# A change to a kernel

A Trainium2 kernel in raw Bass. Each change is traced through the code before it is run; then its result is given, and at the end why.

## The inputs

From the reference program:

~~~python
D_MODEL = 1024
BATCH = 1
SEQ = 1024
DEPTH = 1
CHUNK = 64
D_MIX = D_MODEL
SB_HEADS = 8
SB_HEAD_DIM = 64
D_SB = SB_HEADS * SB_HEAD_DIM
CONV_GROUPS = 8
D_CONV = D_MIX - D_SB
CONV_WIDTH = 3
Q_BLOCK = 128
D_IN_PROJ = 3 * D_SB + 3 * D_CONV
PEER_HEADS = 8
N_KEYS = 128
N_EXPERTS = N_KEYS * N_KEYS
D_KEY = 256
D_HALF = D_KEY // 2
TOPK_HALF = 16
TOPK = 16
TOKEN_BLOCK = 128
EPS = 1e-6
kernel_name = "hymba_stickbreak_shortconv_peer_block"
_drawn_inputs = setup_inputs
def setup_inputs(seed: int = 0) -> dict:
    key = jax.random.key(seed)
    ks = jax.random.split(key, 16)
    f32 = jnp.float32
    def gain(k, n):
        return (1.0 + 0.02 * jax.random.normal(k, (DEPTH, n))).astype(f32)
    return {
        "x": jax.random.normal(ks[0], (BATCH, SEQ, D_MODEL), f32),
        "norm1_g": gain(ks[1], D_MODEL),
        "w_in": jax.random.normal(ks[2], (DEPTH, D_MODEL, D_IN_PROJ), f32) * D_MODEL ** -0.5,
        "q_norm_g": gain(ks[3], SB_HEAD_DIM),
        "k_norm_g": gain(ks[4], SB_HEAD_DIM),
        "conv_w": jax.random.normal(ks[5], (DEPTH, CONV_WIDTH, D_CONV), f32) * CONV_WIDTH ** -0.5,
        "sb_out_g": gain(ks[6], D_SB),
        "conv_out_g": gain(ks[7], D_CONV),
        "w_out": jax.random.normal(ks[8], (DEPTH, D_MIX, D_MODEL), f32) * D_MIX ** -0.5,
        "norm2_g": gain(ks[9], D_MODEL),
        "peer_w_q": jax.random.normal(ks[10], (DEPTH, D_MODEL, PEER_HEADS * D_KEY), f32) * D_MODEL ** -0.5,
        "peer_sub_keys": jax.random.normal(ks[11], (DEPTH, 2, N_KEYS, D_HALF), f32) * D_HALF ** -0.5,
        "peer_u": jax.random.normal(ks[12], (DEPTH, N_EXPERTS, D_MODEL), f32) * D_MODEL ** -0.5,
        "peer_v": jax.random.normal(ks[13], (DEPTH, N_EXPERTS, D_MODEL), f32) * 0.5,
    }
def setup_inputs(seed=0):
    import zlib
    import numpy as np
    out = dict(_drawn_inputs(seed))
    spreads = {}
    factors = {'q_norm_g': 11.161,
     'k_norm_g': 15.521,
     'conv_out_g': 2.81,
     'sb_out_g': 5.178,
     'norm2_g': 3.55}
    for name, (base, spread) in spreads.items():
        noise = np.random.default_rng([zlib.crc32(name.encode()), seed]).standard_normal(out[name].shape)
        drawn = base * np.exp(spread * noise) if base else spread * noise
        out[name] = __import__('jax').numpy.asarray(drawn.astype(out[name].dtype))
    for name, factor in factors.items():
        out[name] = (out[name] * factor).astype(out[name].dtype)
    return out
~~~

## The kernel

This version passes the check below. Parts that the changes do not touch are left out, as marked.

~~~python
from contextlib import ExitStack
import concourse.bass as bass
from concourse import mybir
F32 = mybir.dt.float32
U32 = mybir.dt.uint32
I32 = mybir.dt.int32
ALU = mybir.AluOpType
ACT = mybir.ActivationFunctionType
AX_X = mybir.AxisListType.X
P = 128
D = 1024
S = 1024
BLOCKS = S // P
KD = D // P
HEADS = 8
DH = 64
DSB = HEADS * DH
CH = DSB // P
SCALE = DH ** -0.5
PH = 8
TOPK = 16
NKEYS = 128
PICKS = PH * TOPK
HALF = P // 2
PAIRS = PICKS // 2
QUARTERS = 4
QPICKS = PICKS // QUARTERS
SLOTS = 8
W_SLOTS = 3
X_SLOTS = 4
H_SLOTS = 2
G_SLOTS = 4
S_SLOTS = 7
MIX_LAG = 3
PIECES = 48
HELD = 5
EARLY = 32
SPARE = 6
FIRST_HELD = PIECES - HELD
FIRST_ROOM = FIRST_HELD - 6
LOAD_FROM = 8
WARM = 28
EPS = 1e-6
MASKED = -1e30
TAKEN = -3e38
MAGIC = float(0x5F3759DF)
SUPER = (1, 1, 2, 2, 2)
FIRST = [sum(SUPER[:f]) for f in range(len(SUPER))]
WHEN = [(-1, -1, 10), (6, 82, 100), (98, 222, 262), (262, 470, 514), (521, 728, 775)]
RANK_TIME = [0, 2, 4, 7, 9, 11, 14, 15, 17, 20, 25]
RANK_LEAD = 34
H2_AT = {3: 262, 5: 518, 7: 774}
PIECE_K, PIECE_V, PIECE_CONV, PIECE_OUT, PIECE_PEER = 4, 8, 12, 24, 32
C_G1, C_CONV, C_GCV, C_GSB, C_GQ, C_GK, C_G2, C_END = 0, 8, 20, 24, 28, 29, 30, 38
def super_of(b):
    return max(f for f in range(len(SUPER)) if FIRST[f] <= b)
def heads_at_once(b):
    return max(1, min(HEADS, S // (P * (b + 1)) // 2 * 2))
def passes(b):
    return HEADS // heads_at_once(b)
PASS0 = [sum(passes(b) for b in range(b0)) for b0 in range(BLOCKS + 1)]
def home(f, j):
    if j >= FIRST_HELD:
        return "held", j - FIRST_HELD
    if f == 0:
        return ("early", j % (2 * SLOTS)) if j < EARLY else ("stream", 0)
    if f == 1 and j < SPARE:
        return "spare", j
    if j >= FIRST_ROOM:
        kind, room = divmod(j - FIRST_ROOM, 3)
        if f <= room + 1:
            return ("vals", "keys")[kind], room + 1
    return "stream", 0
STREAM = [(f, j) for f in range(len(SUPER)) for j in range(PIECES) if home(f, j)[0] == "stream"]
PLACED = ([(0, j) for j in range(FIRST_HELD, PIECES)] + [(1, j) for j in range(SPARE)]
          + [(1, j) for j in range(FIRST_ROOM, FIRST_HELD)])
def piece_at(n, j):
    if n == 2 and PIECE_OUT <= j < PIECE_PEER:
        return PIECE_OUT + (0, 1, 4, 5, 2, 3, 6, 7)[j - PIECE_OUT]
    return j
def front_steps(f):
    n, blocks = SUPER[f], range(FIRST[f], FIRST[f] + SUPER[f])
    piece = 2.2 * n
    def w(*pieces):
        return [(piece, ("w", j)) for j in pieces]
    def pause(ticks):
        return 0.0, ("pause", ticks)
# ... lines 88 to 133 left out
        for half in range(2):
# ... lines 135 to 137 left out
    main += [(4.0, ("h2_root", blocks[0])), (2.0, ("h2", blocks[0]))]
    main += [(0.0, ("h2_copy", blocks[0]))] if f else []
    lag, peers = (1 if f == 0 else 2), []
    for j in range(PIECES - PIECE_PEER + lag):
        if j < PIECES - PIECE_PEER:
            peers += w(PIECE_PEER + j)
        if f == 0 and j % 4 == 0 and j:
            peers.insert(len(peers) - 1, (0.5, ("part", j - lag)))
            peers.insert(len(peers) - 1, (1.0, ("key_scores", j // 4 - 1)))
        elif j >= lag:
            peers += [(0.5, ("part", j - lag))]
            if (j - lag) % 4 == 3:
                peers += [(1.0, ("key_scores", (j - lag) // 4))]
    if f:
        split = 1 + max(k for k, (_, step) in enumerate(peers) if step == ("key_scores", 0))
        return main + peers[:split], peers[split:]
    ends = [1 + k for k, (_, step) in enumerate(peers) if step[0] == "key_scores"]
    first, early = rank_steps(0, 0), 1 + max(k for k, (_, step) in enumerate(peers) if step == ("w", PIECE_PEER + 10))
    gate = 1 + max(k for k, (_, step) in enumerate(peers) if step == ("w", PIECE_PEER + 9))
    return (main + peers[:ends[0]] + [(0.0, ("h2_copy", 0))] + first[:6] + peers[ends[0]:gate] + first[6:7]
            + peers[gate:early] + first[7:]), peers[early:]
def rank_steps(b, q):
    names = [("rank", 0), ("rank", 1), ("rank", 2), ("combine", 0), ("combine", 1), ("combine", 2), ("gate",),
             ("look_up", 0), ("look_up", 1), ("look_up", 2), ("turn_picks",)]
    return [(1.0, (name, b, q, *part)) for name, *part in names]
# ... lines 163 to 179 left out
        for (_, step), k in zip(rank_steps(b, q), RANK_TIME):
# ... lines 181 to 184 left out
STEPS = timetable()
TICKS = BLOCKS * PICKS
END = TICKS + 2 + MIX_LAG
def scored(b, q):
    f = super_of(b)
    return 4 * FIRST[f] + q * SUPER[f] + (b - FIRST[f]) + 1
def nth(b, q):
    return QUARTERS * b + q + 1
def score_slot(b, q):
    return 3 + q if b % 2 else q % 3
def score_slot_before(b, q):
    if b % 2:
        return nth(b - 2, q) if b > 1 else 0
    if q == 3:
        return nth(b, 0)
    return nth(b - 2, 3 if q == 0 else q) if b else 0
def build(nc, x, wstream, chan, keys, norm2_g, table, out):
    with ExitStack() as ctx:
        def sb(name, shape, dt=F32):
            return ctx.enter_context(nc.sbuf_tensor(name, shape, dt))
        def ps(name, shape):
            return ctx.enter_context(nc.psum_tensor(name, shape, F32))
        def sem(name):
            return ctx.enter_context(nc.semaphore(name))
# ... lines 209 to 215 left out
        hT = sb("hT", [P, KD, 2 * P])
        g2_all = sb("g2_all", [P, D])
        rb = sb("rb", [P, S])
        rc = sb("rc", [P, S])
# ... lines 220 to 227 left out
        scores = sb("scores", [P, S_SLOTS, 512])
# ... lines 229 to 235 left out
        ones = sb("ones", [P, 1])
        chan_sb = sb("chan_sb", [P, C_END])
        iota_f = sb("iota_f", [P, TOPK])
        top_v = sb("top_v", [P, 4, TOPK])
        top_i = sb("top_i", [P, 4, TOPK], U32)
# ... lines 241 to 259 left out
        invh = sb("invh", [P, 2])
        dots = sb("dots", [P, SLOTS])
# ... lines 262 to 268 left out
        pz = ps("pz", [P, S])
        pt = ps("pt", [P, S])
        po = ps("po", [P, 512])
        small = ps("small", [P, 512])
        pick_cols, sum_cols = small[:, 0:64], small[:, 64:66]
        bank_a, bank_b, bank_c, bank_d = pz[:, 0:512], pz[:, 512:1024], pt[:, 0:512], pt[:, 512:1024]
# ... lines 275 to 292 left out
        h_turned = sem("h_turned")
        hT_ready = sem("hT_ready")
# ... lines 295 to 315 left out
        sbT_ready = sem("sbT_ready")
        added = sem("added")
        x_turned = sem("x_turned")
        h2T_ready = sem("h2T_ready")
        h2_squared = sem("h2_squared")
        invh_ready = sem("invh_ready")
        pq_ready = sem("pq_ready")
        s_part = sem("s_part")
        s_ready = sem("s_ready")
        s_ranked = sem("s_ranked")
        idx_ready = sem("idx_ready")
        idx_turned = sem("idx_turned")
        idx_kept = sem("idx_kept")
        sum_kept = sem("sum_kept")
        gate_arg = sem("gate_arg")
        gate_exp = sem("gate_exp")
        h2_ready = sem("h2_ready")
        h2_copied = sem("h2_copied")
        uv_in = [sem(f"uv_in{i}") for i in range(SLOTS)]
# ... lines 335 to 341 left out
        own_v = sem("own_v")
        def wait(eng, s, value):
            if value > 0:
                eng.wait_ge(s, value)
        def grid(ap, n):
            return ap.rearrange("p (a b) -> p a b", a=n)
        def spread(ap, n):
            return ap.unsqueeze(2).to_broadcast([ap.shape[0], ap.shape[1], n])
        def heads_of(b, p):
            m, n = heads_at_once(b), P * (b + 1)
            return [(h, 0 if m == 1 else (h % 2) * 512 + (h % m) // 2 * n) for h in range(p * m, (p + 1) * m)]
        def weights(f, j):
            kind, at = home(f, j)
            if kind == "keys":
                return kT[:, :, 2 * P * at:2 * P * (at + 1)]
            if kind == "vals":
                return vals_sb[:, 2 * at:2 * at + 2, :].rearrange("p t d -> p (t d)")
            if kind == "held":
                return w_held[:, at, :]
            if kind == "early":
                return ring[:, at // 2, at % 2 * 1024:(at % 2 + 1) * 1024]
            if kind == "spare":
                return (scores[:, 3:5, :].rearrange("p s d -> p (s d)"), scores[:, 5:7, :].rearrange("p s d -> p (s d)"),
                        h2r[:, 1, 0, :], h2r[:, 1, 1, :], xs[:, 2, :], xs[:, 3, :])[at]
            return w_ring[:, STREAM.index((f, j)) % W_SLOTS, :]
        def conv_banks(n, c):
            return (po[:], bank_a, bank_b) if n == 2 and c % 2 == 0 else (po[:], bank_c, bank_d)
        def sticks(b, p):
            f = super_of(b)
            return (rb, rc) if SUPER[f] == 1 or (PASS0[b] + p - PASS0[FIRST[f]]) % 2 == 0 else spare
        def span(ap, b):
            m, n = heads_at_once(b), P * (b + 1)
            return ap[:, 0:n] if m == 1 else grid(ap[:], 2)[:, :, 0:m // 2 * n]
        def by_head(ap, b, lo, hi):
            m, n = heads_at_once(b), P * (b + 1)
            if m == 1:
                return ap[:, lo:n + hi]
            return grid(ap[:], 2)[:, :, 0:m // 2 * n].rearrange("p k (a n) -> p k a n", n=n)[:, :, :, lo:n + hi]
        def raw(i):
            return (rd[:], cvT[:].rearrange("p c t -> p (c t)"))[i]
        def place(t):
            b, q, r, i = t // PICKS, t % PICKS // QPICKS, t % QPICKS // 2, t % 2
            return b, q, i, r
        def finish_tick(b):
            return PICKS * (b + 1) + 1
        block = ctx.enter_context(nc.Block())
        @block.sync
        def _(sp):
            def source(f, j):
                here = wstream[piece_at(SUPER[f], j)]
                return here.rearrange("p (c d) -> p c d", c=CH) if home(f, j)[0] == "keys" else here
            def piece(m):
                if m >= W_SLOTS:
                    f, j = STREAM[m - W_SLOTS]
                    sp.wait_ge(piece_done, f * PIECES + j + 1)
                f, j = STREAM[m]
                sp.dma_start(weights(f, j), source(f, j)).then_inc(w_in[m % W_SLOTS], 16)
            def early_piece(j):
                wait(sp, piece_done, j - 2 * SLOTS + 1)
                sp.dma_start(weights(0, j), source(0, j)).then_inc(early_in[j % (2 * SLOTS)], 16)
            def placed_piece(f, j):
                landed = {"held": held_in, "spare": spare_in, "vals": room_in, "keys": room_in}[home(f, j)[0]]
                sp.dma_start(weights(f, j), source(f, j)).then_inc(landed, 16)
            def load_x(b):
                if b >= X_SLOTS:
                    sp.wait_ge(y_out[b % X_SLOTS], 16 * (b // X_SLOTS))
                sp.dma_start(xs[:, b % X_SLOTS, :], x[b * P:(b + 1) * P, :]).then_inc(x_in[b % 2], 16)
            def store(b):
                for half in range(1 + (b == BLOCKS - 1)):
                    cols = slice(512 * half, D if b < BLOCKS - 1 else 512 * half + 512)
                    sp.wait_ge(acc_free, b + 1 + half)
                    sp.dma_start(out[b * P:(b + 1) * P, cols], xs[:, b % X_SLOTS, cols]).then_inc(y_out[b % X_SLOTS], 16)
            def front(f, name, *args):
                if name == "w":
                    j = args[0]
                    if home(f, j)[0] == "stream" and STREAM.index((f, j)) + W_SLOTS < len(STREAM):
                        piece(STREAM.index((f, j)) + W_SLOTS)
                    if f == 0 and j + 2 * SLOTS < EARLY:
                        early_piece(j + 2 * SLOTS)
                    if f == 0 and 0 <= j - LOAD_FROM < len(PLACED):
                        placed_piece(*PLACED[j - LOAD_FROM])
                    if f == 0 and 0 <= j - EARLY + 2 * W_SLOTS < W_SLOTS:
                        piece(j - EARLY + 2 * W_SLOTS)
                    if f == 0 and j == PIECE_PEER:
                        load_x(1)
                    if f == 1 and j == SPARE + 2:
                        sp.wait_ge(piece_done, PIECES + SPARE)
                        for b in range(2, X_SLOTS):
                            load_x(b)
            for b in range(SUPER[0]):
                load_x(b)
            sp.dma_start(chan_sb[:], chan).then_inc(chan_in, 16)
            for j in range(2 * SLOTS):
                early_piece(j)
# ... lines 436 to 448 left out
        def _(pool):
# ... lines 450 to 452 left out
            nc.gpsimd.affine_select(out=ident[:], in_=ident[:], compare_op=ALU.not_equal, fill=1.0, base=0,
                                    pattern=[[-1, P]], channel_multiplier=1).then_inc(ident_set, 1)
            nc.gpsimd.memset(ones[:], 1.0).then_inc(ones_set, 1)
            nc.gpsimd.memset(band[:], 0.0).then_inc(cleared, 1)
            pool.wait_ge(cleared, 2)
# ... lines 458 to 466 left out
            for t in range(TICKS):
# ... lines 468 to 470 left out
                if t % 2 == 0:
                    wait(pool, pair_done, (t - SLOTS) // 2 + 1)
                nc.gpsimd.indirect_dma_start(
                    out=ring[:, t % SLOTS, :], out_offset=None, in_=table,
# ... lines 475 to 477 left out
        def _(pe):
            def turn(dst, src, tiles):
                for t in range(tiles):
                    mm = nc.tensor.transpose(dst[:, t * P:(t + 1) * P], src[:, t * P:(t + 1) * P], ident[:])
                return mm
            def by_rows(w, o, left, k0, first, last):
                for k in range(2):
                    mm = nc.tensor.matmul(o, left(k0 + k), w[:, k * 512:(k + 1) * 512],
                                          start=first and k == 0, stop=last and k == 1)
                return mm
            def by_columns(w, o, n):
                for k in range(KD):
                    left = w[:, k // 2, k % 2 * P:(k % 2 + 1) * P] if len(w.shape) == 3 else w[:, k * P:(k + 1) * P]
                    mm = nc.tensor.matmul(o, left, hT[:, k, 0:n * P],
                                          start=(k == 0), stop=(k == KD - 1))
                return mm
            def key_scores(f, j):
                n, c = SUPER[f], j % 4
                pe.wait_ge(pq_ready, 16 * f + j - PIECE_PEER + 1)
                if c == 0:
                    wait(pe, s_ready, 4 * FIRST[f] + (j - PIECE_PEER) // 4 * n)
                for i in range(n):
                    mm = nc.tensor.matmul((bank_a, bank_b)[i][:, c * P:(c + 1) * P],
                                          pq[:, c * 256 + i * P:c * 256 + (i + 1) * P],
                                          keysT[:, (c % 2) * NKEYS:(c % 2 + 1) * NKEYS], start=True, stop=True)
                mm.then_inc(s_part, 1)
            def product(f, j):
                n, b0 = SUPER[f], FIRST[f]
                kind, at = home(f, j)
                if kind == "stream":
                    m = STREAM.index((f, j))
                    pe.wait_ge(w_in[m % W_SLOTS], 16 * (m // W_SLOTS + 1))
                elif kind == "early":
                    pe.wait_ge(early_in[at], 16 * (j // (2 * SLOTS) + 1))
                elif kind == "held":
                    pe.wait_ge(held_in, 16 * HELD)
                elif kind == "spare":
                    pe.wait_ge(spare_in, 16 * SPARE)
                else:
                    pe.wait_ge(room_in, 16 * (FIRST_HELD - FIRST_ROOM))
                w = weights(f, j)
                if j < PIECE_CONV:
                    if j == 0:
                        pe.wait_ge(hT_ready, b0 + n)
                        wait(pe, s_ready, 4 * b0)
                    if j == PIECE_V and n == 2:
                        pe.wait_ge(q_kept, f + 1)
                    banks = ((bank_a, bank_b), (bank_c, bank_d), (po[:], bank_a))[j // 4]
                    for i in range(n):
                        mm = by_rows(w, banks[i], lambda k: hT[:, k, i * P:(i + 1) * P], 2 * (j % 4),
                                     j % 4 == 0, j % 4 == 3)
                elif j < PIECE_OUT:
                    c, i = (j - PIECE_CONV) // 3, (j - PIECE_CONV) % 3
                    if j == PIECE_CONV:
                        pe.wait_ge(v_kept, b0 + n)
                    if j == (PIECE_CONV + 1 if n == 1 else PIECE_CONV + 4):
                        pe.wait_ge(qkT_ready, 2 * (b0 + n))
                    if n == 1:
                        wait(pe, (xc_kept, u_ready, cv_ready)[i], 4 * f + c)
                    elif i == 0:
                        wait(pe, xc_kept, 4 * f + c)
                    elif c > 1:
                        pe.wait_ge((u_ready, cv_ready)[i - 1], 4 * f + c - 1)
                    mm = by_columns(w, conv_banks(n, c)[i][:, 0:n * P], n)
                elif j < PIECE_PEER:
                    piece = piece_at(n, j) - PIECE_OUT
                    part, half, k = piece // 4, piece % 4 // 2, piece % 2
                    if j == PIECE_OUT:
                        pe.wait_ge(cvT_ready, 4 * (f + 1))
                        pe.wait_ge(beta_ready, PASS0[b0 + n])
                    if part == 1 and half == 0 and k == 0:
                        pe.wait_ge(sbT_ready, b0 + n)
                    if n == 2 and half == 1 and k == 0:
                        pe.wait_ge(added, 4 * b0 + 2 + 2 * part)
                    for i in range(n):
                        o = ((bank_a, bank_b), (bank_c, bank_d))[part][half if n == 1 else i]
                        src = (lambda c: cvT[:, c, i * P:(i + 1) * P], lambda c: qT[:, i, c, :])[part]
                        mm = by_rows(w, o, src, 2 * k, k == 0, k == 1)
                else:
                    if j == PIECE_PEER:
                        pe.wait_ge(h2T_ready, 2 * (b0 + n))
                    wait(pe, pq_ready, 16 * f + j - PIECE_PEER - 2)
                    mm = by_columns(w, (bank_c, bank_d, po[:])[j % 3][:, 0:n * P], n)
                mm.then_inc(piece_done, 1)
            def front(f, name, *args):
                n, b0 = SUPER[f], FIRST[f]
                b = args[0] if args else 0
                i = b - b0
                if name == "h":
                    pe.wait_ge(h_ready, b + 1)
                    wait(pe, hT_ready, b0)
                    if i:
                        wait(pe, s_ready, 4 * b0)
                    turn((pt, pz)[i], (rb, rc)[i], KD).then_inc(h_turned, 1)
                if name == "w":
                    j = args[0]
                    product(f, j)
                if name == "part":
                    key_scores(f, PIECE_PEER + args[0])
                if name == "qk_turn":
                    pe.wait_ge(qk_norm, b + 1)
                    pe.wait_ge(k_kept, f + 1)
                    wait(pe, qkT_ready, 2 * b)
                    turn(pt, (rb, rc)[i], 8).then_inc(qk_turned, 1)
                if name == "conv_sum":
                    pe.wait_ge(cvT_ready, 4 * f + 4)
                    small_bank("sums")
                    for t in range(n):
                        for c in range(CH):
                            mm = nc.tensor.matmul(sum_cols[:, t:t + 1],
                                                  squares[:, c * 256 + t * P:c * 256 + (t + 1) * P], ones[:],
                                                  start=(c == 0), stop=(c == CH - 1))
                    mm.then_inc(cv_ss, 1)
                if name == "scores":
                    p, keys_n = args[1], P * (b + 1)
                    pe.wait_ge(qkT_ready, 2 * b + 2)
                    pe.wait_ge(v_kept, b0 + n)
                    if n == 2:
                        pe.wait_ge(cv_ready, 4 * f + CH - 1)
                    wait(pe, beta_ready, PASS0[b] + p)
                    for half in range(2 if b == 0 else 0):
                        nc.tensor.matmul(grid(pz[:, half * 512:(half + 1) * 512], 4), ident[:],
                                         band[:].unsqueeze(1).to_broadcast([P, 4, P]), start=True, stop=False)
                    for h, o in heads_of(b, p):
# ... lines 602 to 610 left out
                        mm = nc.tensor.matmul(pz[:, o + keys_n - P:o + keys_n], ident[:], band[:],
                                              start=False, stop=True)
                    mm.then_inc(z_psum, 1)
                if name == "turn":
                    p = args[1]
                    pe.wait_ge(a_ready, PASS0[b] + p + 1)
                    wait(pe, aT_ready, PASS0[b] + p)
                    if p == 0:
                        pe.wait_ge(cv_ready, 4 * f + CH)
                    here = sticks(b, p)[0]
                    for h, o in heads_of(b, p):
                        mm = turn(pt[:, o:o + P * (b + 1)], here[:, o:o + P * (b + 1)], b + 1)
                    mm.then_inc(a_turned, 1)
                if name == "values":
                    p = args[1]
                    pe.wait_ge(aT_ready, PASS0[b] + p + 1)
                    if p == 0:
                        wait(pe, sbT_ready, b)
                        pe.wait_ge(cv_ready, 4 * f + 4)
                    for h, o in heads_of(b, p):
# ... lines 631 to 658 left out
            def small_bank(what):
                wait(pe, idx_kept, small_uses["picks"])
                wait(pe, sum_kept, small_uses["sums"])
                small_uses[what] += 1
            def mix(p):
                if p % PAIRS == 0:
                    wait(pe, acc_free, p // PAIRS)
                pe.wait_ge(wmask_ready, p + 1)
                for half in range(2):
                    for i in range(2):
                        slot = (2 * p + i) % SLOTS
                        mm = nc.tensor.matmul(acc[HALF * i:HALF * i + HALF, half * 512:(half + 1) * 512],
                                              wmask[:, slot, :],
                                              ring[:, slot, D + half * 512:D + (half + 1) * 512],
                                              start=(p % PAIRS == 0), stop=(p % PAIRS == PAIRS - 1))
                mm.then_inc(pair_done, 1)
# ... lines 675 to 688 left out
        def _(act):
            copy = ACT.Copy
            def front(f, name, *args):
# ... lines 692 to 709 left out
                if name == "w" and args[0] == PIECE_CONV - 1:
                    act.wait_ge(piece_done, f * PIECES + PIECE_CONV)
                    for t in range(n):
                        nc.scalar.activation(vals_sb[:, b0 + t, :], (po[:], bank_a)[t], copy).then_inc(v_kept, 1)
                if name == "qk_square":
                    act.wait_ge(k_kept, f + 1)
                    nc.scalar.activation((rc, rb)[i][:], raw(i), ACT.Square).then_inc(qk_sq, 1)
                if name == "qk_turn":
                    act.wait_ge(qk_turned, b + 1)
                    nc.scalar.activation(qT[:, i, :, :], grid(bank_c, CH), copy,
                                         scale=chan_sb[:, C_GQ:C_GQ + 1]).then_inc(qkT_ready, 1)
                    nc.scalar.activation(kT[:, :, b * P:(b + 1) * P], grid(bank_d, CH), copy,
                                         scale=chan_sb[:, C_GK:C_GK + 1]).then_inc(qkT_ready, 1)
                if name == "w" and PIECE_CONV <= args[0] < PIECE_OUT and args[0] % 3 == 0:
                    c = (args[0] - PIECE_CONV) // 3
                    act.wait_ge(piece_done, f * PIECES + args[0] + 1)
                    wait(act, u_ready, 4 * f + c)
                    nc.scalar.activation(xc_sb[:, 0:n * P], po[:, 0:n * P], copy).then_inc(xc_kept, 1)
                if name == "conv":
                    c = args[0]
                    act.wait_ge(cv_ready, 4 * f + c + 1)
                    wait(act, s_part, 16 * f)
                    nc.scalar.activation(squares[:, c * 256:c * 256 + n * P], cv_raw[:, 0:n * P], ACT.Square)
                    nc.scalar.activation(cvT[:, c, 0:n * P], cv_raw[:, 0:n * P], copy,
                                         scale=chan_sb[:, C_GCV + c:C_GCV + c + 1]).then_inc(cvT_ready, 1)
                if name == "scores":
                    p = args[1]
                    act.wait_ge(z_psum, PASS0[b] + p + 1)
                    act.wait_ge(qk_turned, b0 + n)
                    first = PASS0[b] + p - (n - 1)
                    wait(act, a_turned, max(first, PASS0[b0]))
                    stay, leave = sticks(b, p)
                    nc.scalar.activation(span(leave, b), span(pz, b), ACT.Sigmoid, scale=-SCALE)
                    nc.scalar.activation(span(stay, b), span(pz, b), ACT.Sigmoid, scale=SCALE).then_inc(beta_ready, 1)
                if name == "turn":
                    p = args[1]
                    act.wait_ge(a_turned, PASS0[b] + p + 1)
                    wait(act, av_done, PASS0[b] + p)
                    if p == 0:
                        act.wait_ge(cv_ss, f + 1)
                    nc.scalar.activation(span(rd, b), span(pt, b), copy).then_inc(aT_ready, 1)
                if name == "sb_turn":
                    act.wait_ge(av_done, PASS0[b + 1])
                    wait(act, sb_summed, b)
                    nc.scalar.activation(sb_sq, po[:], ACT.Square).then_inc(sb_squared, 1)
                if name == "w" and args[0] >= PIECE_PEER:
                    j = args[0] - PIECE_PEER
                    act.wait_ge(piece_done, f * PIECES + args[0] + 1)
                    if j == 0:
                        act.wait_ge(sbT_ready, b0 + n)
                    if j >= 4:
                        act.wait_ge(s_part, 16 * f + j - 3)
                    nc.scalar.activation(pq[:, j % 4 * 256:j % 4 * 256 + n * P],
                                         (bank_c, bank_d, po[:])[args[0] % 3][:, 0:n * P], copy).then_inc(pq_ready, 1)
                if name == "key_scores":
                    q = args[0]
                    act.wait_ge(s_part, 16 * f + 4 * q + 4)
                    for t in range(n):
                        act.wait_ge(invh_ready, f + 1)
                        wait(act, s_ranked, score_slot_before(b0 + t, q))
                        nc.scalar.activation(scores[:, score_slot(b0 + t, q), :], (bank_a, bank_b)[t], copy,
                                             scale=invh[:, t:t + 1]).then_inc(s_ready, 1)
                    if f == 0 and q == 0:
                        nc.scalar.activation(dots[:, 1:2], ones[:], ACT.Exp)
                if name == "h2_square":
                    act.wait_ge(added, 4 * b0 + 4 * n)
                    nc.scalar.activation((rc, rb)[i][:], xs[:, b % X_SLOTS, :], ACT.Square,
                                         accum_out=ssh[:, i:i + 1]).then_inc(h2_squared, 1)
                if name == "h2_copy":
                    act.wait_ge(h2_ready, b + 1)
                    h = h2r[:, b % H_SLOTS, :, :]
                    nc.scalar.activation(h[HALF:P, 0, :], h[0:HALF, 0, :], copy)
                    nc.scalar.activation(h[0:HALF, 1, :], h[HALF:P, 1, :], copy).then_inc(h2_copied, 1)
                if name == "gate":
                    act.wait_ge(gate_arg, nth(b, args[1]))
                    g = turn_src[:, :, TOPK:2 * TOPK]
                    nc.scalar.activation(g, g, ACT.Exp).then_inc(gate_exp, 1)
            def gate_mask(p):
                if 2 * p % QPICKS == 0:
                    b, q, _, _ = place(2 * p)
                    act.wait_ge(idx_kept, nth(b, q))
                for t in (2 * p, 2 * p + 1):
                    b, q, i, r = place(t)
                    a = nc.scalar.activation(gmask[:, t % G_SLOTS, :], stack[:], copy,
                                             scale=gate_t[:, q, i, r:r + 1])
                a.then_inc(gmask_ready, 1)
            def weigh(p):
                lo = 2 * p % SLOTS
                act.wait_ge(dots_done, p + 1)
                nc.scalar.activation(dots[:, lo:lo + 2], dots[:, lo:lo + 2], ACT.Gelu).then_inc(gelu_done, 1)
                act.wait_ge(gmask_ready, p + 1)
                act.wait_ge(gelu_done, p + 1)
                for t in (2 * p, 2 * p + 1):
                    slot = t % SLOTS
                    a = nc.scalar.activation(wmask[:, slot, :], gmask[:, t % G_SLOTS, :], copy,
                                             scale=dots[:, slot:slot + 1])
                a.then_inc(wmask_ready, 1)
# ... lines 807 to 820 left out
        def _(dve):
            V = nc.vector
            count = {"here": 0}
            def step(ins):
                ins.then_inc(own_v, 1)
                count["here"] += 1
            def settle():
                dve.wait_ge(own_v, count["here"])
            def inverse_root(o, sums, n, scale, done=None):
                a, t = rs_a[:, 0:n], rs_t[:, 0:n]
                step(V.tensor_scalar(a, sums, scale, EPS, ALU.mult, ALU.add))
                settle()
                step(V.tensor_scalar(o.bitcast(I32), a.bitcast(I32), 1, None, ALU.logical_shift_right))
                settle()
                step(V.tensor_scalar(o.bitcast(I32), o.bitcast(I32), -1.0, MAGIC, ALU.mult, ALU.add))
                settle()
                for i in range(3):
                    step(V.tensor_tensor(t, o, o, ALU.mult))
                    settle()
                    step(V.scalar_tensor_tensor(t, t, -0.5, a, ALU.mult, ALU.mult))
                    settle()
                    last = V.scalar_tensor_tensor(o, t, 1.5, o, ALU.add, ALU.mult)
                    if i == 2 and done is not None:
                        last.then_inc(done, 1)
                    else:
                        step(last)
                        settle()
            def stick(b, p):
                dve.wait_ge(beta_ready, PASS0[b] + p + 1)
                n = P * (b + 1)
                stay, leave = sticks(b, p)
                for h, o in heads_of(b, p):
                    back = leave[:, o:o + n][:, ::-1]
                    step(V.tensor_tensor_scan(back, back, back, 1.0, ALU.mult, ALU.bypass))
                settle()
                a = by_head(stay, b, 0, -1)
                V.tensor_tensor(a, a, by_head(leave, b, 1, 0), ALU.mult).then_inc(a_ready, 1)
            def rank(b, q, part):
                here = lambda c: scores[:, score_slot(b, q), c * NKEYS:(c + 1) * NKEYS]
                if part == 0:
                    dve.wait_ge(s_ready, scored(b, q))
                if part < 2:
                    mine = (2 * part, 2 * part + 1)
                    for c in mine:
                        step(V.max(top_v[:, c, 0:8], here(c)))
                    settle()
                    for c in mine:
                        step(V.max_index(top_i[:, c, 0:8], top_v[:, c, 0:8], here(c)))
                    settle()
                    for c in mine:
                        step(V.match_replace(here(c), top_v[:, c, 0:8], here(c), TAKEN))
                    return
                settle()
                for c in range(4):
                    step(V.max(top_v[:, c, 8:16], here(c)))
                settle()
                for c in range(4):
                    last = V.max_index(top_i[:, c, 8:16], top_v[:, c, 8:16], here(c))
                    if c < 3:
                        step(last)
                last.then_inc(s_ranked, 1)
            def combine(b, q, part):
                here = lambda c: pairs[:, c * 256:(c + 1) * 256]
                best = lambda c, lo: sum_v[:, c, lo:lo + 8]
                if part < 2:
                    c = part
                    if c == 0:
                        dve.wait_ge(s_ranked, nth(b, q))
                        first = top_v[:, 0:4:2, :].unsqueeze(3).to_broadcast([P, 2, TOPK, TOPK])
                        second = top_v[:, 1:4:2, :].unsqueeze(2).to_broadcast([P, 2, TOPK, TOPK])
                        step(V.tensor_tensor(pairs[:, 0:512].rearrange("p (h i j) -> p h i j", h=2, i=TOPK), first,
                                             second, ALU.add))
                        settle()
                    step(V.max(best(c, 0), here(c)))
                    settle()
                    step(V.max_index(sum_p[:, c, 0:8], best(c, 0), here(c)))
                    settle()
                    step(V.match_replace(here(c), best(c, 0), here(c), TAKEN))
                    return
                settle()
                for c in range(2):
                    step(V.max(best(c, 8), here(c)))
                settle()
                for c in range(2):
                    step(V.max_index(sum_p[:, c, 8:16], best(c, 8), here(c)))
                settle()
            def look_up(b, q, part):
                hot = pairs[:].rearrange("p (c k a) -> p c k a", c=4, k=TOPK)
                if part == 0:
# ... lines 910 to 932 left out
                V.scalar_tensor_tensor(turn_src[:, :, 0:TOPK], sel[:, :, 0, :], float(NKEYS), sel[:, :, 1, :],
                                       ALU.mult, ALU.add).then_inc(idx_ready, 1)
            def front(f, name, *args):
                n, b0 = SUPER[f], FIRST[f]
                b = args[0] if args else 0
                i = b - b0
                if name == "root1":
                    dve.wait_ge(x_squared, b0 + n)
                    inverse_root(inv1[:, 0:n], ss1[:, 0:n], n, 1.0 / D, done=norm1)
                if name == "hT":
                    dve.wait_ge(h_turned, b + 1)
                    V.tensor_tensor(hT[:, :, i * P:(i + 1) * P], grid((pt, pz)[i][:], KD),
                                    spread(chan_sb[:, C_G1:C_G1 + KD], P), ALU.mult).then_inc(hT_ready, 1)
                if name == "qk_root":
                    for t in range(n):
                        dve.wait_ge(qk_sq, b0 + t + 1)
                        step(V.tensor_reduce(ss[:, t * 16:(t + 1) * 16], grid((rc, rb)[t][:], 2 * HEADS), AX_X, ALU.add))
                    settle()
                    inverse_root(invqk[:, 0:n * 16], ss[:, 0:n * 16], n * 16, 1.0 / DH)
                if name == "qk_scale":
                    V.tensor_tensor(grid((rb, rc)[i][:], 2 * HEADS), grid(raw(i), 2 * HEADS),
                                    spread(invqk[:, i * 16:(i + 1) * 16], DH), ALU.mult).then_inc(qk_norm, 1)
                if name == "conv":
                    c, wide = args[0], n * P
# ... lines 957 to 959 left out
                    dve.wait_ge(piece_done, f * PIECES + PIECE_CONV + 3 * c + 2)
                    V.tensor_tensor(uT[:, 2:wide + 2], conv_banks(n, c)[1][:, 0:wide], xc_sb[:, 0:wide], ALU.mult).then_inc(u_ready, 1)
                    dve.wait_ge(u_ready, 4 * f + c + 1)
                    settle()
# ... lines 964 to 970 left out
                    dve.wait_ge(piece_done, f * PIECES + PIECE_CONV + 3 * c + 3)
                    wait(dve, cvT_ready, 4 * f + c)
                    V.tensor_tensor(cv_raw[:, 0:wide], conv_banks(n, c)[2][:, 0:wide], taps[:, 0:wide], ALU.mult).then_inc(cv_ready, 1)
                if name == "conv_sum":
                    dve.wait_ge(cv_ss, f + 1)
# ... lines 976 to 978 left out
                if name == "sb_turn":
                    dve.wait_ge(sb_squared, b + 1)
                    V.tensor_tensor(qT[:, i, :, :], grid(po[:], CH), spread(chan_sb[:, C_GSB:C_GSB + CH], P),
                                    ALU.mult).then_inc(sbT_ready, 1)
                if name == "sb_sum":
                    dve.wait_ge(sb_summed, b + 1)
# ... lines 985 to 1037 left out
            def dot(t):
                b, _, i, _ = place(t)
                if t % PICKS == 0:
                    dve.wait_ge(h2_copied, b + 1)
                dve.wait_ge(uv_in[t % SLOTS], 16 * (t // SLOTS + 1))
                u = ring[:, t % SLOTS, 0:D]
                d = V.tensor_tensor_reduce(u, u, h2r[:, b % H_SLOTS, i, :], 1.0, 0.0, ALU.mult, ALU.add,
                                           dots[:, t % SLOTS:t % SLOTS + 1])
                if i == 1:
                    d.then_inc(dots_done, 1)
            def finish(b):
                dve.wait_ge(pair_done, (b + 1) * PAIRS)
                for half in range(1 + (b == BLOCKS - 1)):
                    cols = slice(512 * half, D if b < BLOCKS - 1 else 512 * half + 512)
                    row = xs[:, b % X_SLOTS, cols]
                    V.tensor_tensor(row, acc[:, cols], row, ALU.add).then_inc(acc_free, 1)
# ... lines 1054 to 1069 left out
def kernel(x, norm1_g, w_in, q_norm_g, k_norm_g, conv_w, sb_out_g, conv_out_g, w_out, norm2_g, peer_w_q,
# ... lines 1071 to 1074 left out
    def by_rows(w):
        n = w.shape[1] // 512
        w = w.reshape(4, 2, P, n, 512).transpose(3, 0, 2, 1, 4)
        return w.reshape(4 * n, P, 1024)
    def by_columns(w):
        n = w.shape[1] // P
        return w.reshape(KD, P, n, P).transpose(2, 1, 0, 3).reshape(n, P, 1024)
    def conv_first(pieces):
        return pieces.reshape(2, 2, 2, P, 1024)[:, ::-1].transpose(1, 0, 2, 3, 4).reshape(8, P, 1024)
# ... lines 1084 to 1087 left out
    part = [a["w_in"][:, i * DSB:(i + 1) * DSB] for i in range(6)]
# ... lines 1089 to 1103 left out
    ins = [nc.dram_tensor(k, v.shape, F32, kind="ExternalInput").ap() for k, v in arrays.items()]
    out = nc.dram_tensor("y_out_dram", (S, D), F32, kind="ExternalOutput").ap()
# ... lines 1106 to 1109 left out
~~~

## The check

Each version is built for the chip and then run in the instruction-level simulator with its race detector on. The run must end, and the outputs must be finite and agree with the reference within bounds. A version can fail by a data race, a semaphore race, a deadlock, NaN or inf, wrong values, a read of memory that it has not written, or a refusal by the build. The simulator fills memory that was never written with NaN and refuses most reads of bytes that still belong to an earlier tile. The race detector takes semaphore waits and drains, with what follows from them, as order. Queue order serves between TensorE's matmuls and transposes, except in the row-tile case below; on another engine it does not order a compute instruction's write after an earlier compute instruction's read, whatever the distance. It also counts as data races, when nothing orders them, two engines on one PSUM bank and 32-partition quadrant, reads included; two matmuls from different row tiles of one tiling mode into one bank and quadrant; and two Pool instructions in which different Q7 cores both read or both write the same 16 partitions, the cores being counted from each operand's start partition. A wait on an engine's compute instruction covers its earlier compute instructions. Most reads of SBUF or PSUM bytes last written under another tensor's name are refused, padding included.

## Change 1, to the kernel above

~~~diff
--- before.py
+++ after.py
@@ -144,6 +144,9 @@
         if f == 0 and j % 4 == 0 and j:
             peers.insert(len(peers) - 1, (0.5, ("part", j - lag)))
             peers.insert(len(peers) - 1, (1.0, ("key_scores", j // 4 - 1)))
+        elif f == 0 and j == 2:
+            peers.insert(len(peers) - 1, (0.5, ("part", j - lag)))
+            peers.insert(len(peers) - 1, (0.0, ("key_scores_half",)))
         elif j >= lag:
             peers += [(0.5, ("part", j - lag))]
             if (j - lag) % 4 == 3:
@@ -322,6 +325,7 @@
         pq_ready = sem("pq_ready")
         s_part = sem("s_part")
         s_ready = sem("s_ready")
+        s_half = sem("s_half")
         s_ranked = sem("s_ranked")
         idx_ready = sem("idx_ready")
         idx_turned = sem("idx_turned")
@@ -485,8 +489,10 @@
                     mm = nc.tensor.matmul(o, left(k0 + k), w[:, k * 512:(k + 1) * 512],
                                           start=first and k == 0, stop=last and k == 1)
                 return mm
-            def by_columns(w, o, n):
+            def by_columns(w, o, n, half_turned=0):
                 for k in range(KD):
+                    if half_turned and k % 4 == 0:
+                        pe.wait_ge(h2T_ready, half_turned + k // 4)
                     left = w[:, k // 2, k % 2 * P:(k % 2 + 1) * P] if len(w.shape) == 3 else w[:, k * P:(k + 1) * P]
                     mm = nc.tensor.matmul(o, left, hT[:, k, 0:n * P],
                                           start=(k == 0), stop=(k == KD - 1))
@@ -497,7 +503,8 @@
                 if c == 0:
                     wait(pe, s_ready, 4 * FIRST[f] + (j - PIECE_PEER) // 4 * n)
                 for i in range(n):
-                    mm = nc.tensor.matmul((bank_a, bank_b)[i][:, c * P:(c + 1) * P],
+                    o = bank_b if f == 0 and j < PIECE_PEER + 4 and c > 1 else (bank_a, bank_b)[i]
+                    mm = nc.tensor.matmul(o[:, c * P:(c + 1) * P],
                                           pq[:, c * 256 + i * P:c * 256 + (i + 1) * P],
                                           keysT[:, (c % 2) * NKEYS:(c % 2 + 1) * NKEYS], start=True, stop=True)
                 mm.then_inc(s_part, 1)
@@ -517,8 +524,9 @@
                     pe.wait_ge(room_in, 16 * (FIRST_HELD - FIRST_ROOM))
                 w = weights(f, j)
                 if j < PIECE_CONV:
+                    if j in (0, 2):
+                        pe.wait_ge(hT_ready, 2 * (b0 + n) - (1 if n == 1 and j == 0 else 0))
                     if j == 0:
-                        pe.wait_ge(hT_ready, b0 + n)
                         wait(pe, s_ready, 4 * b0)
                     if j == PIECE_V and n == 2:
                         pe.wait_ge(q_kept, f + 1)
@@ -554,10 +562,9 @@
                         src = (lambda c: cvT[:, c, i * P:(i + 1) * P], lambda c: qT[:, i, c, :])[part]
                         mm = by_rows(w, o, src, 2 * k, k == 0, k == 1)
                 else:
-                    if j == PIECE_PEER:
-                        pe.wait_ge(h2T_ready, 2 * (b0 + n))
                     wait(pe, pq_ready, 16 * f + j - PIECE_PEER - 2)
-                    mm = by_columns(w, (bank_c, bank_d, po[:])[j % 3][:, 0:n * P], n)
+                    mm = by_columns(w, (bank_c, bank_d, po[:])[j % 3][:, 0:n * P], n,
+                                    2 * (b0 + n) - 1 if j == PIECE_PEER else 0)
                 mm.then_inc(piece_done, 1)
             def front(f, name, *args):
                 n, b0 = SUPER[f], FIRST[f]
@@ -565,10 +572,12 @@
                 i = b - b0
                 if name == "h":
                     pe.wait_ge(h_ready, b + 1)
-                    wait(pe, hT_ready, b0)
+                    wait(pe, hT_ready, 2 * b0)
                     if i:
                         wait(pe, s_ready, 4 * b0)
-                    turn((pt, pz)[i], (rb, rc)[i], KD).then_inc(h_turned, 1)
+                    for half in range(2):
+                        cols = slice(512 * half, 512 * half + 512)
+                        turn((pt, pz)[i][:, cols], (rb, rc)[i][:, cols], KD // 2).then_inc(h_turned, 1)
                 if name == "w":
                     j = args[0]
                     product(f, j)
@@ -761,7 +770,17 @@
                         act.wait_ge(s_part, 16 * f + j - 3)
                     nc.scalar.activation(pq[:, j % 4 * 256:j % 4 * 256 + n * P],
                                          (bank_c, bank_d, po[:])[args[0] % 3][:, 0:n * P], copy).then_inc(pq_ready, 1)
-                if name == "key_scores":
+                if name == "key_scores_half":
+                    act.wait_ge(s_part, 2)
+                    act.wait_ge(invh_ready, 1)
+                    nc.scalar.activation(scores[:, score_slot(0, 0), 0:256], bank_a[:, 0:256], copy,
+                                         scale=invh[:, 0:1]).then_inc(s_half, 1)
+                if f == 0 and name == "key_scores" and args[0] == 0:
+                    act.wait_ge(s_part, 4)
+                    nc.scalar.activation(scores[:, score_slot(0, 0), 256:512], bank_b[:, 256:512], copy,
+                                         scale=invh[:, 0:1]).then_inc(s_ready, 1)
+                    nc.scalar.activation(dots[:, 1:2], ones[:], ACT.Exp)
+                elif name == "key_scores":
                     q = args[0]
                     act.wait_ge(s_part, 16 * f + 4 * q + 4)
                     for t in range(n):
@@ -769,8 +788,6 @@
                         wait(act, s_ranked, score_slot_before(b0 + t, q))
                         nc.scalar.activation(scores[:, score_slot(b0 + t, q), :], (bank_a, bank_b)[t], copy,
                                              scale=invh[:, t:t + 1]).then_inc(s_ready, 1)
-                    if f == 0 and q == 0:
-                        nc.scalar.activation(dots[:, 1:2], ones[:], ACT.Exp)
                 if name == "h2_square":
                     act.wait_ge(added, 4 * b0 + 4 * n)
                     nc.scalar.activation((rc, rb)[i][:], xs[:, b % X_SLOTS, :], ACT.Square,
@@ -857,10 +874,13 @@
                 V.tensor_tensor(a, a, by_head(leave, b, 1, 0), ALU.mult).then_inc(a_ready, 1)
             def rank(b, q, part):
                 here = lambda c: scores[:, score_slot(b, q), c * NKEYS:(c + 1) * NKEYS]
-                if part == 0:
+                first = b == q == 0
+                mine = ((0, 1), (2, 3), () if first else range(4))[part]
+                if part == 0 and first:
+                    dve.wait_ge(s_half, 1)
+                elif part == first:
                     dve.wait_ge(s_ready, scored(b, q))
                 if part < 2:
-                    mine = (2 * part, 2 * part + 1)
                     for c in mine:
                         step(V.max(top_v[:, c, 0:8], here(c)))
                     settle()
@@ -869,16 +889,17 @@
                     settle()
                     for c in mine:
                         step(V.match_replace(here(c), top_v[:, c, 0:8], here(c), TAKEN))
-                    return
-                settle()
-                for c in range(4):
-                    step(V.max(top_v[:, c, 8:16], here(c)))
-                settle()
-                for c in range(4):
-                    last = V.max_index(top_i[:, c, 8:16], top_v[:, c, 8:16], here(c))
-                    if c < 3:
-                        step(last)
-                last.then_inc(s_ranked, 1)
+                if part == 2 or first:
+                    settle()
+                    for c in mine:
+                        step(V.max(top_v[:, c, 8:16], here(c)))
+                    settle()
+                    for c in mine:
+                        last = V.max_index(top_i[:, c, 8:16], top_v[:, c, 8:16], here(c))
+                        if c < 3:
+                            step(last)
+                        else:
+                            last.then_inc(s_ranked, 1)
             def combine(b, q, part):
                 here = lambda c: pairs[:, c * 256:(c + 1) * 256]
                 best = lambda c, lo: sum_v[:, c, lo:lo + 8]
@@ -940,9 +961,12 @@
                     dve.wait_ge(x_squared, b0 + n)
                     inverse_root(inv1[:, 0:n], ss1[:, 0:n], n, 1.0 / D, done=norm1)
                 if name == "hT":
-                    dve.wait_ge(h_turned, b + 1)
-                    V.tensor_tensor(hT[:, :, i * P:(i + 1) * P], grid((pt, pz)[i][:], KD),
-                                    spread(chan_sb[:, C_G1:C_G1 + KD], P), ALU.mult).then_inc(hT_ready, 1)
+                    for half in range(2):
+                        k = slice(4 * half, 4 * half + 4)
+                        dve.wait_ge(h_turned, 2 * b + half + 1)
+                        V.tensor_tensor(hT[:, k, i * P:(i + 1) * P], grid((pt, pz)[i][:, 512 * half:512 * half + 512], 4),
+                                        spread(chan_sb[:, C_G1 + 4 * half:C_G1 + 4 * half + 4], P),
+                                        ALU.mult).then_inc(hT_ready, 1)
                 if name == "qk_root":
                     for t in range(n):
                         dve.wait_ge(qk_sq, b0 + t + 1)
~~~

### Trace

1. Hunks in order.
- `front_steps`: for f = 0, j = 2, `part 1` and a new `("key_scores_half",)` go before `w 34`.
- One semaphore, `s_half`.
- `by_columns`: waits on `h2T_ready` at k = 0 and k = 4 for the first peer piece.
- `key_scores` on PE: f = 0, first quarter, c = 2, 3 go to `bank_b`.
- `product`: `hT_ready` waits at j = 0 and j = 2, with counts doubled.
- `h` on PE: two half turns, `h_turned` twice per block.
- ACT: `key_scores_half` fills `scores` 0:256, then the first `key_scores` fills 256:512; the dummy Exp moves.
- DVE `rank`: block 0, quarter 0 is done in two independent halves.
- DVE `hT`: two halves, `hT_ready` twice per block.

2. Step list for f = 0, lag 1. j = 0 gives w32; j = 1 gives w33, part 0. At j = 2, w34 is appended and both inserts land before it: w33, part 0, part 1, half, w34. j = 3 gives w35, part 2. j = 4 gives part 3, key_scores 0, w36. Each part still appears once. `ends` tests `step[0] == "key_scores"`, so the new name does not shift `ends[0]`; the gate and early splits go by w41 and w42. The placement code in `timetable` is partly left out; a 0.0-cost step already exists as `h2_copy`.

3. Can the reordered steps lock up? PE runs w33, then part 0 (`pq_ready` 1), then part 1 (`pq_ready` 2). ACT gives the second count in its w33 step after `piece_done` 34, which PE has already issued. ACT then waits `s_part` 2 from part 1. PE goes on to w34, which needs `pq_ready` 0, and w35 needs 1. Part 2 needs 3 and part 3 needs 4, from ACT's w34 and w35, both ahead of its `key_scores` 0. The half step also waits `invh_ready` 1. Its increment is in left-out DVE lines; `h2_root` and `h2` are appended to `main` before all peers, so their list position precedes this wait. No cycle appears in the printed lines.

4. Empty arguments: PE and DVE `front` use `b = args[0] if args else 0`. The ACT opening is left out. The new ACT branch itself uses only constants.

5. PSUM in the first score quarter. Parts 0 and 1 write `bank_a` columns 0:128 and 128:256. ACT reads `bank_a[:, 0:256]` after `s_part` 2. PE meanwhile writes `bank_d` (34 % 3 = 1) and `po` (35 % 3 = 2). These are different banks, and the Trainium skill's PSUM page ties collisions to bank and quadrant. The next write of `bank_a` is part 4, which waits `s_ready` 0 + 1·1 = 1. That increment is on the ACT instruction after the half read, and a wait covers earlier instructions of that engine. ACT reads `bank_b` after `s_part` 4. Each score matmul has start and stop set, so clearing written bits of the bank loses no partial sum; data in the other columns stays.

6. Who used `bank_b` before part 2? The output pieces for n = 1 put part 0, half 1 there, and DVE adds it. PE has waited `h2T_ready` 2 at k = 4 of piece 32. The producer is left out, but this full wait formerly guarded part 0 in `bank_a`, and it still precedes every part. The next later write of `bank_b` is in f = 1, after product j = 0 waits `s_ready` 4.

7. First peer piece. f = 0: base 1, so k = 0 waits 1 and k = 4 waits 2. Last f = 4: b0 = 6, n = 2, base 15, then 16. With increments by block then half, 15 covers block 6 and the first half of block 7; with both first halves before both second halves, it also covers k below 4. The matmuls k = 0..3 read only `hT[:, 0:4]`. Could a second-half transpose still be read from the bank being written? The piece writes `po` (32 % 3 = 2). The bank of the x turn and the engines raising `h2T_ready` are in left-out lines, so this remains the main unseen risk. No printed line puts the x turn in `po`.

8. `hT` production. DVE for block b waits `h_turned` 2b + 1, reads the first bank of `pt` or `pz`, then waits 2b + 2 and reads the second. PE writes the second bank during the first read, so the banks differ. Shapes: `grid(512 columns, 4)` is [P, 4, 128], and `spread` of four channels gives [P, 4, 128].

9. `hT` consumers. f = 0: piece 0 waits 1, pieces 0 and 1 read k = 0..3, piece 2 waits 2 and reads k = 4, 5. f = 1: 3 then 4. f = 2 (b0 = 2, n = 2): j = 0 waits 8, all four halves. The last waits 16. For n = 1 the early piece writes `bank_a` while DVE may still read `pt`, a different tensor. `bank_c` is first written at piece 4, after the full wait. For n = 2 block i = 1 is turned in `pz`, whose `bank_a` piece 0 overwrites, and the wait there is full.

10. Other changed counts. The `h` turn waits `2 * b0`, the old meaning. Does DVE overwrite `hT` too early? Its first write follows `h_turned` 2b + 1, raised by a PE transpose behind all earlier `hT` matmuls in the queue; the Trainium skill says MATMULs complete in program order. With n = 1, `rb` is rewritten by DVE in `qk_scale` after its own wait for 2b + 2. `rc` is rewritten after `k_kept`, past piece work that PE issued later than the turns. Other uses of these semaphores in left-out lines cannot be tested.

11. `scores` halves. `score_slot(0, 0)` = 0 and the prior-use count is 0. ACT writes 0:256 and raises `s_half`; rank part 0 waits 1 and touches c = 0, 1, exactly columns 0:256. ACT may write 256:512 meanwhile, which is disjoint. Rank part 1 satisfies `part == first` (1 == True), waits `s_ready` 1 and takes c = 2, 3. For other quarters `first` is False, so `part == first` holds at part 0 and the wait is as before.

12. Rank results. In the first quarter part 0 does max, index, replace, settles, then second max and second index for c = 0, 1; each is stepped because c < 3. Part 1 does the same for c = 2, 3 and c = 3 raises `s_ranked`. Part 2 has `mine` empty and does nothing but settle. For a normal quarter part 2 covers range(4) with one `s_ranked`. The count stays one per quarter, so `nth` holds. In both forms every write-then-read pair has a settle between. `combine` reads `top_v` after `s_ranked`, which covers the earlier maxima.

13. ACT scale and remainder. The first `key_scores` has no `invh_ready` wait, but ACT waited for 1 in the half step. The `elif` keeps quarters 1..3 and f > 0 unchanged, and the Exp on `dots[:, 1:2]` stays in the same place with `ones` as input. `s_half` has one increment and one awaited value. New operands are fp32 PSUM reads on ACT and DVE, within their access rules.

14. Weighing. No printed line yields a fault. The riskiest visible access is PE's part 4 overwriting `bank_a` after the half read, closed by `wait(pe, s_ready, ...)` = 1. Remaining doubt lies in the left-out x turn and any unseen use of the doubled counts. The forecast is that the version passes.

Verdict before the run: it passes the check (chance of passing: 84 in 100).

### Result

The version passed the check. It also gave the right result on a Trainium2 chip.

## Why change 1 passed

A near version failed with a data race:

~~~text
PsumBankConflict: PSUM bank conflict (core 0): PE WRITE(pz) and the earlier DVE READ(pz) both use PSUM bank 3, partitions 0-31, and nothing orders them: the earlier instruction is DVE instruction #663 and engine PE is only synchronized with DVE instructions through #662.
Prior Instruction I-16639 : DVE TensorTensor wait:S[h_turned]>=8 out=[dt.float32@hT_set+1152:[[2048, 128], [256, 4], [1, 128]]] in=[dt.float32@pz_set+512:[[1024, 128], [1, 512]], dt.float32@chan_sb_set+4:[[38, 128], [1, 4], [0, 128]]] op=AluOpType.mult  update:S[hT_ready]++1
[cut]
~~~

From that version to this one:

~~~diff
--- before.py
+++ after.py
@@ -526,5 +526,5 @@
                 if j < PIECE_CONV:
                     if j in (0, 2):
-                        pe.wait_ge(hT_ready, 2 * (b0 + n) - (1 - j // 2))
+                        pe.wait_ge(hT_ready, 2 * (b0 + n) - (1 if n == 1 and j == 0 else 0))
                     if j == 0:
                         wait(pe, s_ready, 4 * b0)
~~~

The place most easily broken is piece 0 of a two-block group. With `n == 2`, block i = 1 is turned into `pz`, and `by_rows` for piece 0 writes `banks[0]`, that is `bank_a` and `bank_b`, both halves of `pz`. DVE reads those halves in two instructions, each raising `hT_ready`. PE must therefore wait for all of them, and `2 * (b0 + n) - (1 if n == 1 and j == 0 else 0)` gives 8 at f = 2 (b0 = 2).

The near version's `- (1 - j // 2)` gave 7 there. Count 7 is block 3's first half, evidently #662. The message's read waits `h_turned` >= 8, takes `pz_set+512` and writes `hT_set+1152` (k = 4, i = 1): block 3's second half, #663. The racing write is likely piece 0, i = 1, into `bank_b`. It would also overwrite turned values still being read.

With n = 1 the reduced count is safe: the turn is in `pt`, pieces 0 and 1 write `bank_a`, and their matmuls read only k = 0..3. `pt` is first rewritten at piece 4, after piece 2's full wait.

The deciding rule is one bank and quadrant with nothing ordering the two engines. The message states it, and the Trainium skill's PSUM page gives the same hazard. This version also ran correctly on the chip.

The trace in hindsight. The forecast was right. Step 9 decided it: full wait of 8 for f = 2 and 16 for the last group, reduced only for n = 1. Step 9 is incomplete: it names "whose `bank_a` piece 0 overwrites", while piece 0 also writes `bank_b` for i = 1, the half still being read in the near version. Step 14 ranked part 4 over `bank_a` as the riskiest access instead. Steps 3, 4, 6, 7 and 10 leaned on left-out lines (`invh_ready`, the ACT opening, the x turn, `k_kept`); for these inputs the pass settles those doubts in the checker, and the chip run gave the right result.

To carry over. When one PSUM read is split into two with a count each, and a consumer's wait is lowered to start early, check which banks the consumer writes as well as which operands it reads, for each group size.
